# A change to a kernel

A Trainium2 kernel in Tile. Each change is traced through the code before it is run; then its result is given, and at the end why.

## The inputs

From the reference program:

~~~python
D_MODEL = 1024
BATCH = 1
SEQ = 256
DEPTH = 1
HEAD_DIM = 64
Q_BLOCK = 128
A_HEADS = 4
IDX_HEADS = 4
IDX_DIM = 32
DSA_TOPK = 256
B_HEADS = 4
N_NSA_KV = 6
CMP_BLOCK = 32
CMP_STRIDE = 16
CMP_HIDDEN = 256
SLC_BLOCK = 64
SLC_TOPN = 16
WINDOW = 512
FORCE_SCORE = 1e9
C_HEADS = 4
C_VDIM = 2 * HEAD_DIM
N_BUCKETS = 32
MAX_DISTANCE = 128
N_BIAS_HEADS = A_HEADS + B_HEADS + C_HEADS
N_EXPERTS = 32
TOP_K = 4
D_FF = D_MODEL
SWIGLU_LIMIT = 7.0
SWIGLU_ALPHA = 1.702
DN_ALPHA = (2 * DEPTH) ** 0.25
DN_BETA = (8 * DEPTH) ** -0.25
LN_EPS = 1e-5
A_W = A_HEADS * HEAD_DIM
B_W = B_HEADS * HEAD_DIM
C_W = C_HEADS * C_VDIM
IN_SIZES = (A_HEADS * HEAD_DIM, HEAD_DIM, HEAD_DIM,
            IDX_HEADS * IDX_DIM, IDX_DIM, IDX_HEADS,
            B_HEADS * HEAD_DIM, N_NSA_KV * HEAD_DIM, 3 * B_HEADS,
            C_HEADS * 2 * HEAD_DIM, C_HEADS * 2 * HEAD_DIM, C_W,
            3 * D_MODEL)
D_IN = sum(IN_SIZES)
kernel_name = "hybrid_dsa_nsa_diff_moe_deepnorm_adaln"
def setup_inputs(seed: int = 0) -> dict:
    key = jax.random.key(seed)
    ks = jax.random.split(key, 32)
    L, D = DEPTH, D_MODEL
    cmp_in = CMP_BLOCK * HEAD_DIM
    return {
        "x": _normal(ks[0], (BATCH, SEQ, D), 1.0),
        "c": _normal(ks[1], (BATCH, D), 1.0),
        "rel_bias": _normal(ks[2], (N_BUCKETS, N_BIAS_HEADS), 0.5),
        "mod_attn_w": _normal(ks[3], (L, D, 3 * D), 0.1 * D ** -0.5),
        "mod_attn_b": _normal(ks[4], (L, 3 * D), 0.02),
        "w_in": _normal(ks[5], (L, D, D_IN), D ** -0.5),
        "cmp_pos": _normal(ks[6], (L, 2, CMP_BLOCK, HEAD_DIM), 0.1),
        "cmp_w1": _normal(ks[7], (L, 2, cmp_in, CMP_HIDDEN), cmp_in ** -0.5),
        "cmp_w2": _normal(ks[8], (L, 2, CMP_HIDDEN, HEAD_DIM), CMP_HIDDEN ** -0.5),
        "diff_lambda": _normal(ks[9], (L, 4, HEAD_DIM), 0.1),
        "diff_norm_g": 1.0 + _normal(ks[10], (L, C_VDIM), 0.02),
        "w_branch_a": _normal(ks[11], (L, A_W, D), A_W ** -0.5),
        "w_branch_b": _normal(ks[12], (L, B_W, D), B_W ** -0.5),
        "w_branch_c": _normal(ks[13], (L, C_W, D), C_W ** -0.5),
        "w_out": _normal(ks[14], (L, D, D), DN_BETA * D ** -0.5),
        "ln1_g": 1.0 + _normal(ks[15], (L, D), 0.02),
        "ln1_b": _normal(ks[16], (L, D), 0.02),
        "mod_ffn_w": _normal(ks[17], (L, D, 3 * D), 0.1 * D ** -0.5),
        "mod_ffn_b": _normal(ks[18], (L, 3 * D), 0.02),
        "router_w": _normal(ks[19], (L, D, N_EXPERTS), D ** -0.5),
        "router_b": _normal(ks[20], (L, N_EXPERTS), 0.01),
        "exp_w_gu": _normal(ks[21], (L, N_EXPERTS, D, 2 * D_FF), D ** -0.5),
        "exp_b_gu": _normal(ks[22], (L, N_EXPERTS, 2 * D_FF), 0.02),
        "exp_w_down": _normal(ks[23], (L, N_EXPERTS, D_FF, D), DN_BETA * D_FF ** -0.5),
        "exp_b_down": _normal(ks[24], (L, N_EXPERTS, D), 0.02),
        "ln2_g": 1.0 + _normal(ks[25], (L, D), 0.02),
        "ln2_b": _normal(ks[26], (L, D), 0.02),
    }
def setup_inputs(seed=0):
    import zlib
    import numpy as np
    out = dict(_drawn_inputs(seed))
    spreads = {}
    factors = {'cmp_pos': 3.288,
     'diff_lambda': 5.356,
     'diff_norm_g': 6.158,
     'router_b': 4.155,
     'exp_b_gu': 8.0,
     'exp_b_down': 6.38,
     'ln2_g': 2.801,
     'ln2_b': 2.803}
    for name, (base, spread) in spreads.items():
        noise = np.random.default_rng([zlib.crc32(name.encode()), seed]).standard_normal(out[name].shape)
        drawn = base * np.exp(spread * noise) if base else spread * noise
        out[name] = __import__('jax').numpy.asarray(drawn.astype(out[name].dtype))
    for name, factor in factors.items():
        out[name] = (out[name] * factor).astype(out[name].dtype)
    return out
~~~

## The kernel

This version passes the check below. Parts that the changes do not touch are left out, as marked.

~~~python
import math
from contextlib import ExitStack
import numpy as np
import concourse.bass as bass
import concourse.tile as tile
from concourse import mybir
F32 = mybir.dt.float32
F32R = mybir.dt.float32r
I32 = mybir.dt.int32
AF = mybir.ActivationFunctionType
OP = mybir.AluOpType
AX = mybir.AxisListType
S = 256
D = 1024
NE = 32
LAM_INIT = 0.2
ALPHA = 2.0 ** 0.25
EPS = 1e-5
NEG = -1e30
TAKEN = -3e38
# ... lines 21 to 31 stand in the diff
    j = np.arange(128)[None, :]
    parts = [
        ("ident", (p == j)),
        ("upper", (p < j)),
        ("ones", np.ones((128, 128))),
        ("fold16", (p % 16 == np.arange(16)[None, :])),
        ("iota", np.where(j < CAP, j - BIG, 0.0) + 0 * p),
        ("iota64", np.arange(64)[None, :] - BIG + 0 * p),
        ("diag", np.where(j <= p, 0.0, NEG)),
# ... lines 41 to 47 stand in the diff
        ("side", (p // 64 == np.arange(2)[None, :])),
    ]
    first = ("upper", "fold16", "diag", "cmp0", "cmp1", "swap")
    groups = []
    for early in (False, True):
        at, arrays = 0, []
        for name, a in parts:
            if (name in first) == early:
# ... lines 56 to 61 left out
def _buckets():
# ... lines 63 to 65 left out
    nf = np.maximum(n, 1).astype(np.float32)
    large = 16 + (np.log(nf / np.float32(16)) / np.float32(math.log(8.0)) * np.float32(16)).astype(np.int32)
    b = np.where(n < 16, n, np.minimum(large, 31))
    one = np.zeros((33, 384), np.float32)
    one[b[d >= 0], v[d >= 0]] = 1.0
    one[32, d < 0] = NEG
    return one
class Stream:
# ... lines 74 to 80 stand in the diff
        return r
# ... lines 82 to 105 stand in the diff
        self.todo.append((key, get, n, whole))
    def high(self, last):
        while self.highs <= min(last, 2 * len(self.todo) - 1):
            half = self.highs
            u, s = divmod(half, 2)
            key, get, n, whole = self.todo[u]
            if s == 0:
                self.cur = get()
            m = n // 2
            src = self.raw(self.cur[s] if isinstance(self.cur, tuple) else self.cur[:, s * m:(s + 1) * m])[:, :m]
            self.parts[half] = [src, None, None, m]
            self.highs += 1
            if s in whole:
                continue
            hi = self.parts[half][1] = self.rounded()
            self.nc.scalar.activation(hi[:, :m], src, AF.Copy)
    def low(self, last):
        while self.lows <= min(last, self.highs - 1):
            part = self.parts[self.lows]
            src, hi, _, m = part
            self.lows += 1
            if hi is None:
                continue
            part[2] = self.low_slot()
            self.nc.vector.tensor_sub(part[2][:, :m], src, hi[:, :m].bitcast(F32))
# ... lines 131 to 134 left out
    def use(self, key, s):
# ... lines 136 to 138 left out
        src, hi, lo, m = self.parts.pop(h)
# ... lines 140 to 142 left out
def body(tc, A, taps=None):
    nc = tc.nc
    ctx = ExitStack()
    V, ACT, PE, POOL = nc.vector, nc.scalar, nc.tensor, nc.gpsimd
    with ctx:
        wp = ctx.enter_context(tc.tile_pool(name="w", bufs=1))
        cp = ctx.enter_context(tc.tile_pool(name="const", bufs=1))
        psp = ctx.enter_context(tc.tile_pool(name="ps", bufs=8, space=bass.MemoryType.PSUM))
        dp = ctx.enter_context(tc.tile_pool(name="dram", bufs=1, space=bass.MemoryType.DRAM))
        ctx.enter_context(tc.manual_schedule(engines={mybir.EngineType.PE, mybir.EngineType.SP, mybir.EngineType.Pool}))
        W = Stream(nc, wp, 3)
        def ps():
            return psp.tile([128, 512], F32, tag="b", name="b")
        def mm(out, x, w, start, stop, **kw):
            PE.matmul(out, x, w, start=start, stop=stop, skip_group_check=True, **kw)
        def mm3(out, w, xh, xl, start, stop):
            mm(out, w[0], xh, start, False)
            mm(out, w[1], xh, False, False)
            mm(out, w[0], xl, False, stop)
        def mm3b(out, xh, xl, w, start, stop):
# ... lines 163 to 168 stand in the diff
            return (cst1 if early else cst)[:rows, at:at + n]
        eps = cp.tile([128, 1], F32, name="eps")
        V.memset(eps, EPS)
        scol = cp.tile([128, 8], F32, name="scol")
        pp = cp.tile([128, 2, 64], F32, name="pp")
        cnt = cp.tile([128, 32], F32, name="cnt")
        def s8(shape, name, dt=F32):
            return cp.tile(shape, dt, tag="s8", name=name, bufs=6)
        g2d = dp.tile([1, D], F32, name="g2d")
        modd = dp.tile([2, D], F32, name="modd")
        p1 = ExitStack()
        with p1:
            q = p1.enter_context(tc.tile_pool(name="p1", bufs=1))
            def s4(name, shape=(128, D)):
                return q.tile(list(shape), F32, tag="s4", name=name, bufs=9)
# ... lines 184 to 232 left out
            def g1_prepare(k):
# ... lines 234 to 239 left out
                junk = s4("junk")
                for s in (1, 0):
                    V.tensor_tensor_reduce(out=junk, in0=r[s], in1=srow, scale=0.5,
                                           scalar=mb[:, s * 8 + k:s * 8 + k + 1], op0=OP.mult, op1=OP.add,
                                           accum_out=mod[:, s * 8 + k:s * 8 + k + 1])
# ... lines 245 to 255 left out
                )):
                    hi = W.rounded()
                    lo = W.low_slot()
# ... lines 259 to 544 left out
                def half(n):
                    r = W.raw(A["modg"][r0 + n // 2][:, (n % 2) * D:(n % 2 + 1) * D])
                    V.scalar_tensor_tensor(state["a"], r, scol[:, n:n + 1],
                                           state["a"], op0=OP.mult, op1=OP.add)
# ... lines 549 to 554 left out
            def row(i, queue=POOL):
                t = s4("row")
                queue.dma_start(out=t, in_=A["rows"][i].partition_broadcast(128))
                return t
# ... lines 559 to 572 left out
                V.tensor_scalar(R["g2"][:, c], b, 1.0, None, op0=OP.add)
# ... lines 574 to 672 left out
            bias = {1: bias_tile(1), 0: bias_tile(0)}
# ... lines 674 to 706 left out
            def step_of(step):
# ... lines 708 to 726 left out
                def out():
                    nonlocal pending
                    if pending is not None:
                        gate_out(pending)
                        pending = None
# ... lines 732 to 741 left out
                def rows():
# ... lines 743 to 750 left out
                rows()
                product()
                finish()
# ... lines 754 to 761 stand in the diff
                    yb[dq] = [ps(), ps(), ps()]
                w = W.use(("br", dq), s)
                for g, (k0, k1) in enumerate(((0, 2), (2, 4), (4, 8))):
# ... lines 765 to 778 left out
            with tc.manual_schedule(engines={mybir.EngineType.DVE, mybir.EngineType.Activation}):
# ... lines 780 to 793 left out
                for i in range(2):
# ... lines 795 to 797 left out
                    b3 = b.rearrange("p (h t) -> p h t", h=4)
# ... lines 799 to 836 left out
                output(dq - 1)
                merge(dq)
            rest(len(rowtasks))
# ... lines 840 to 862 stand in the diff
            xnT = s8([128, 8, S], "xnT")
            h2 = s8([128, 2, D], "h2")
            x1 = s8([128, 2, D], "x1")
            lgT = s1("lgT", (32, S))
            lgb = ps()
            lg = lgb[:, 0:64].rearrange("p (i e) -> p i e", i=2)
            st, mv, rs = ([sm(f"{n}{i}", (128, w)) for i in range(2)] for n, w in (("st", 2), ("mv", 2), ("rs", 2)))
            halves = (slice(0, 512), slice(512, 1024))
# ... lines 871 to 895 stand in the diff
            def logits(i):
                for k in range(8):
                    mm(lgp[:32, i * 128:(i + 1) * 128], rwg[:, k], xnT[:, k, i * 128:(i + 1) * 128], False, k == 7)
                c = slice(i * 128, (i + 1) * 128)
                ACT.activation(lgT[:, c], lgp[:32, c], AF.Identity, bias=rb)
            def turn_logits(i):
                PE.transpose(lg[:, i], lgT[:, i * 128:(i + 1) * 128], C("ident", 32)[:, 0:32])
            ACT.activation(x1[:, 0, 0:2], eps.to_broadcast([128, 2]), AF.Sqrt)
# ... lines 904 to 910 stand in the diff
            spread(1)
            V.tensor_tensor(rwg, rw, cols[:, 0, :, None].to_broadcast([128, 8, 32]), OP.mult)
            V.tensor_add(rb, rb, lgp[:32, 256:257])
            turn_norm(0)
            norm(1)
# ... lines 916 to 930 stand in the diff
            left = sm("left", (128, 2))
            ex = sm("ex", (128, 2, 32))
            es = sm("es", (128, 2))
            for i in range(2):
                V.max(out=v8[:, i], in_=lg[:, i])
            fourth = v8[:, :, 3:4].to_broadcast([128, 2, 32])
            V.tensor_tensor(ex, lg, v8[:, :, 0:1].to_broadcast([128, 2, 32]), OP.subtract)
# ... lines 938 to 951 left out
            mm(b[:, 64:96], C("ones"), mask[:, 0], True, False)
            mm(b[:, 64:96], C("ones"), mask[:, 1], False, True)
            warm(4)
            V.tensor_mul(ex, ex, mask)
            V.tensor_reduce(es, ex, axis=AX.X, op=OP.add)
            V.reciprocal(es, es)
            V.tensor_tensor(pp[:, :, 32:64], ex, es[:, :, None].to_broadcast([128, 2, 32]), OP.mult)
            V.scalar_tensor_tensor(pp[:, :, 0:32], b[:, 0:64].rearrange("p (i e) -> p i e", i=2), -BIG, mask,
# ... lines 960 to 970 stand in the diff
                    engine.tensor_scalar(sel[:, i], C("iota"), src[:, i, p:p + 1], -float(past), op0=OP.subtract,
# ... lines 972 to 980 stand in the diff
        def at(table, t, f):
            table.setdefault(t, []).append(f)
        def run(table, t):
            for f in table.pop(t, []):
                f()
        class Group:
            def __init__(self, src, members, past=0):
# ... lines 988 to 1000 stand in the diff
                for s, (p, wide) in enumerate(self.members):
                    sel = self.sel[:, :, 128 * s:128 * s + 128]
# ... lines 1003 to 1016 stand in the diff
                        sel = self.sel[:, i, 0:width]
                        if nn == 2:
                            sel = self.sel[:, i].rearrange("p (s j) -> p s j", s=2)[:, :, 0:64]
                        mm(b[:, c * width:(c + 1) * width], tok[:, i, (2 * c2 + c) * 128:(2 * c2 + c + 1) * 128],
                           sel, i == 0, i == 1)
# ... lines 1022 to 1035 stand in the diff
            def slots(self, t):
                n = len(self.members)
                b = ps()
                for s in range(n):
                    for i in range(2):
                        PE.transpose(b[:, s * 256 + i * 128:s * 256 + i * 128 + 128],
                                     self.sel[:, i, s * 128:s * 128 + 128].bitcast(F32), C("ident"))
                at(side, t + 2, lambda: ACT.activation(
                    self.selT[:, 0:n], b[:, 0:n * 256].rearrange("p (s t) -> p s t", s=n), AF.Copy))
            def weights(self, t):
                n = len(self.members)
                b = ps()
                for s, (p, wide) in enumerate(self.members):
                    for i in range(2):
                        mm(b[:, 2 * s:2 * s + 2], self.sel[:, i, s * 128:s * 128 + 128], self.w(i, p), i == 0, i == 1)
                at(side, t + 2, lambda: V.tensor_reduce(self.wsl[:, 0:n], b[:, 0:2 * n].rearrange("p (s r) -> p s r", s=n),
# ... lines 1052 to 1057 stand in the diff
                        run(side, 0)
                self.slots(-2)
                self.weights(-2)
# ... lines 1061 to 1066 stand in the diff
                at(turn, rest + 2, lambda: self.weights(rest + 2))
        acc = []
        class Expert:
            def __init__(self, G, slot, key, pick, t0):
                self.G, self.slot, self.key, self.pick, self.t0 = G, slot, key, pick, t0
                self.gm, self.th, self.act, self.y = {}, {}, {}, {}
            def gate(self, f, v, width, t):
# ... lines 1074 to 1080 left out
            def weigh(self, y):
                wsl = self.G.wsl[:, self.slot:self.slot + 1]
                yh, yl = t2k("yh", 2, F32R), t2k("yl", 1, F32R)
                return (yh, yl, lambda: ACT.activation(yh, y, AF.Copy, scale=wsl),
                        lambda: V.scalar_tensor_tensor(yl, y, wsl, yh.bitcast(F32), op0=OP.mult, op1=OP.subtract))
            def begin_acc(self):
                if not acc:
                    acc.extend([[ps(), ps()], [ps(), ps()]])
        class Wide(Expert):
# ... lines 1090 to 1096 stand in the diff
                        self.b = ps()
# ... lines 1098 to 1107 stand in the diff
                        self.part(f, up, b)
                else:
                    kh, n = divmod(u - 8, 2)
# ... lines 1111 to 1124 stand in the diff
                t = self.t0 + 8 * f + 4 * up + 4
                if not up:
                    return self.gate(f, b, 512, t + 1)
                def finish():
                    gm, up = self.gm[f], self.th[f]
                    V.tensor_scalar(up, b, 7.0, -7.0, op0=OP.min, op1=OP.max)
                    V.scalar_tensor_tensor(gm, up, 1.0, gm, op0=OP.add, op1=OP.mult)
                at(side, t, finish)
                def turned():
# ... lines 1134 to 1142 stand in the diff
                yh, yl, high, low = self.weigh(self.y[n])
# ... lines 1144 to 1154 stand in the diff
                v, odd = divmod(h, 2)
# ... lines 1156 to 1162 stand in the diff
                        self.b = ps()
# ... lines 1164 to 1170 stand in the diff
                        self.part(f, b)
                else:
                    r = v - 8
                    if r == 0:
                        self.y = ps()
                    for k2 in range(2):
                        c = 2 * (r % 2) + k2
# ... lines 1178 to 1182 left out
            def part(self, f, b):
# ... lines 1184 to 1186 left out
                def turned():
# ... lines 1188 to 1200 left out
                    at(side, t + 2, begin)
                    at(side, t + 2, lambda: V.scalar_tensor_tensor(a[:, 0:256], th[:, 0:256], 1.0, gm[:, 0:256],
                                                                   op0=OP.add, op1=OP.mult))
                at(turn, t + 1, turned)
            def leave(self):
                t = self.t0 + 24
                yh, yl, high, low = self.weigh(self.y)
# ... lines 1208 to 1244 stand in the diff
        kcol = mp.tile([128, 2], F32, name="kcol")
# ... lines 1246 to 1262 stand in the diff
        at(turn, 2, lambda: G0.slots(2))
        at(turn, 3, lambda: G0.weights(3))
        def sort_1():
            kj = pq[:, 0]
            V.scalar_tensor_tensor(key, cnt, 32.0, C("key"), op0=OP.mult, op1=OP.add)
            V.scalar_tensor_tensor(kj, key, 1.0, C("id32"), op0=OP.mult, op1=OP.mult, accum_out=kcol[:, 0:1])
# ... lines 1269 to 1279 stand in the diff
            mm(b[0:1, 32:64], kcol[0:32, 0:1], perm[0:32], True, True)
            z = ps()
            for i in range(2):
# ... lines 1283 to 1290 stand in the diff
            for s in range(2):
                b = ps()
                rows = slice(32 * s, 32 * s + 32)
                for i in range(2):
                    mm(b[:, i * 32:i * 32 + 32], ppT[rows, i * 128:(i + 1) * 128], perm[rows], True, True,
                       tile_position=(32 * s, 0))
                def out(s=s, b=b):
                    b = b[:, 0:64].rearrange("p (i e) -> p i e", i=2)
                    if s:
                        half_weights(pqw, b)
                    else:
                        V.tensor_copy(pq, b)
# ... lines 1303 to 1306 left out
        def sort_4():
            bdn = acc_bias[0]
            for i in range(2):
                for n in range(2):
                    mm(acc[i][n], ppT[32:64, i * 128:(i + 1) * 128], bdn[32:64, n * 512:(n + 1) * 512], False, False,
                       tile_position=(32, 0))
        acc_bias = []
        at(first, 35, load_4)
        at(side, 0, sort_1)
        at(turn, 0, sort_2)
        at(turn, 2, sort_3)
# ... lines 1318 to 1382 stand in the diff
            ACT.activation(junk[i], rr[i], AF.Square, bias=mv[i][:, 0:1], accum_out=mv[i][:, 1:2])
            ACT.activation(rs[i][:, 0:1], mv[i][:, 1:2], AF.Sqrt, bias=eps[:], scale=1.0 / D)
        def finish(i, n, queue):
            r = rr[i][:, halves[n]]
            V.scalar_tensor_tensor(r, r, mv[i][:, 0:1], lng[:, halves[n]], op0=OP.add, op1=OP.mult)
            V.scalar_tensor_tensor(r, r, rs[i][:, 0:1], lnb[:, halves[n]], op0=OP.mult, op1=OP.add)
            queue.dma_start(out=A["out"][i][:, halves[n]], in_=r)
# ... lines 1390 to 1397 left out
        ACT.activation(r, r, AF.Identity, bias=rs[0][:, 1:2], scale=rs[0][:, 0:1])
# ... lines 1399 to 1428 left out
    at = np.cumsum([0, 256, 64, 64, 128, 32, 4, 256, 384, 12, 512, 512, 512, 3072])
# ... lines 1430 to 1472 left out
~~~

## The check

Each version is built for the chip and then run in the instruction-level simulator with its race detector on. The run must end, and the outputs must be finite and agree with the reference within bounds. A version can fail by a data race, a semaphore race, a deadlock, NaN or inf, wrong values, a read of memory that it has not written, or a refusal by the build. The simulator fills memory that was never written with NaN and refuses most reads of bytes that still belong to an earlier tile. Tile gives a tile its slot at its first write; tiles of one tag take their slots in the order in which the code first writes them, while other ready work may be reordered; a deadlock over slots is found when the kernel is built.

## Change 1, to the kernel above

~~~diff
--- before.py
+++ after.py
@@ -21,11 +21,13 @@
 BIG = 1000.0
 CAP = 128
 HALF = 64
-WIDE = 9
+FIXED = 2
+WIDE = 8
 RAW_BUFS = 10
 LOW_BUFS = 4
-RAW_MORE = 9
-AHEAD = 3
+RAW_MORE = 11
+PAIRS = 3
+AHEAD = 4
 CONSTS = {}
 def _constants():
     p = np.arange(128)[:, None]
@@ -41,7 +43,7 @@
         ("cmp0", np.where(16 * np.arange(32)[None, :] + 31 <= p, 0.0, NEG)),
         ("cmp1", np.where((16 * np.arange(32)[None, :] + 31 <= p + 128) & (np.arange(32)[None, :] < 15), 0.0, NEG)),
         ("iota32", np.arange(32)[None, :] + 0 * p),
-        ("key", 31 - np.arange(32)[None, :] + np.where(np.arange(32)[None, :] == 0, 1e6, 0) + 0 * p),
+        ("key", 31 - np.arange(32)[None, :] + np.maximum(FIXED - np.arange(32)[None, :], 0) * 1e6 + 0 * p),
         ("swap", (j == (p + 64) % 128)),
         ("id32", (p % 32 == np.arange(32)[None, :])),
         ("row", p),
@@ -74,7 +76,7 @@
     def __init__(self, nc, pool, ahead):
         self.nc, self.pool, self.ahead = nc, pool, ahead
         self.todo, self.highs, self.lows, self.parts, self.at = [], 0, 0, {}, {}
-        self.extra, self.splits, self.subs, self.count = None, 0, 0, 0
+        self.extra, self.big, self.count = None, None, 0
     def raw(self, ap):
         r = self.slot()
         self.nc.sync.dma_start(out=r[:, :ap.shape[-1]], in_=ap)
@@ -82,24 +84,19 @@
     def slot(self):
         if self.extra is None:
             return self.pool.tile([128, 1024], F32, tag="raw", name="raw", bufs=RAW_BUFS)
-        n = self.count % (RAW_BUFS + RAW_MORE)
+        n = self.count % (RAW_BUFS + 4 + LOW_BUFS + RAW_MORE + 2 * PAIRS)
         self.count += 1
-        if n < RAW_BUFS:
-            return self.pool.tile([128, 1024], F32, tag="raw", name="raw", bufs=RAW_BUFS)
-        if n == RAW_BUFS + RAW_MORE - 1:
-            return self.extra.tile([128, 1024], F32, tag="raw3", name="raw", bufs=1)
-        return self.extra.tile([128, 1024], F32, tag="raw2", name="raw", bufs=RAW_MORE - 1)
+        for pool, tag, bufs in ((self.pool, "raw", RAW_BUFS), (self.pool, "hi", 4), (self.pool, "lo", LOW_BUFS),
+                                (self.extra, "raw2", RAW_MORE)):
+            if n < bufs:
+                return pool.tile([128, 1024], F32, tag=tag, name="raw", bufs=bufs)
+            n -= bufs
+        if n % 2 == 0:
+            self.pair = self.big([128, 2, 1024], "raw")
+        return self.pair[:, n % 2]
     def low_slot(self):
-        if self.extra is not None:
-            self.subs += 1
-            if self.subs % (LOW_BUFS + 1) < 1:
-                return self.extra.tile([128, 1024], F32R, tag="lo2", name="lo", bufs=1)
         return self.pool.tile([128, 1024], F32R, tag="lo", name="lo", bufs=LOW_BUFS)
     def rounded(self):
-        if self.extra is not None:
-            self.splits += 1
-            if self.splits % 5 < 1:
-                return self.extra.tile([128, 1024], F32R, tag="hi2", name="hi", bufs=1)
         return self.pool.tile([128, 1024], F32R, tag="hi", name="hi", bufs=4)
     def add(self, key, get, n=2048, whole=()):
         self.at[key] = len(self.todo)
@@ -163,6 +160,17 @@
             mm(out, xh, w[0], start, False)
             mm(out, xh, w[1], False, False)
             mm(out, xl, w[0], False, stop)
+        def add_units(key, half, wide):
+            def get(u):
+                if wide:
+                    return half(u, 0), half(u, 1)
+                if u < 8:
+                    f, r = divmod(u, 4)
+                    return tuple(half(4 * f + 2 * up + r // 2, r % 2) for up in range(2))
+                r = u - 8
+                return tuple(half(8 + 2 * (r // 2) + n, r % 2) for n in range(2))
+            for u in range(12):
+                W.add((key, u), lambda u=u: get(u), whole=(0, 1))
         cst = cp.tile([128, A["cst"].shape[1]], F32, name="cst")
         def C(name, rows=128):
             early, at, n = CONSTS[name]
@@ -754,8 +762,8 @@
             with tc.manual_schedule(engines={mybir.EngineType.DVE, mybir.EngineType.Activation}):
                 for step in range(n_maps + 4):
                     step_of(step)
-            for u in range(12):
-                W.add((0, u), lambda u=u: A["wexp"][0, u])
+            for p in range(FIXED):
+                add_units(p, lambda u, s, p=p: A["wexp"][p, u][:, s * D:(s + 1) * D], False)
             yb, mt = {}, {}
             def branch_half(dq, s):
                 if s == 0:
@@ -840,23 +848,15 @@
             lgp = ps()
             cols = sm("cols", (128, 2, 8))
             rwg = s1("rwg", (128, 8, 32))
-            bgr = s8([128, D], "bgr")
-            bgu = s8([128, D], "bgu", F32R)
-            for s in range(4):
-                nc.sync.dma_start(out=bgr[32 * s:32 * s + 32, :], in_=A["bgu"][s // 2])
-            ACT.activation(bgu, bgr, AF.Copy)
-            for s in (1, 3):
-                r = slice(32 * s, 32 * s + 32)
-                V.tensor_sub(bgu[r], bgr[r], bgu[r].bitcast(F32))
-            R["ln1g"], R["ln1b"] = row(4, nc.sync), row(5, nc.sync)
-            xr = [s4("xr") for _ in range(2)]
+            xr = s8([128, 2, D], "xr")
             for i in range(2):
-                nc.sync.dma_start(out=xr[i], in_=A["x"][i])
+                nc.sync.dma_start(out=xr[:, i], in_=A["x"][i])
             for n, t in enumerate((R["G2"], R["B2"])):
                 POOL.dma_start(out=modd[n:n + 1], in_=t[0:1])
             POOL.dma_start(out=cols, in_=modd.rearrange("n (k p) -> p n k", p=128))
             W.ahead = 1
             output(3)
+            W.high(2 * W.at[0, 0] + RAW_BUFS - 1)
             for k in range(8):
                 mm(lgp[:32, 256:257], rw[:, k], cols[:, 1, k:k + 1], k == 0, k == 7)
             ctx.enter_context(tc.manual_schedule(engines={mybir.EngineType.DVE, mybir.EngineType.Activation}))
@@ -871,25 +871,25 @@
             def add(i, n):
                 r, c = x1[:, i], halves[n]
                 V.tensor_mul(r[:, c], yo[i][n], R["g1h"][:, c])
-                V.scalar_tensor_tensor(r[:, c], xr[i][:, c], ALPHA, r[:, c], op0=OP.mult, op1=OP.add,
+                V.scalar_tensor_tensor(r[:, c], xr[:, i, c], ALPHA, r[:, c], op0=OP.mult, op1=OP.add,
                                        accum_out=st[i][:, n:n + 1])
             def spread(i):
                 V.tensor_scalar(mv[i][:, 0:1], st[i][:, 0:1], st[i][:, 1:2], -1.0 / D, op0=OP.add, op1=OP.mult)
-                ACT.activation(xr[i], x1[:, i], AF.Square, bias=mv[i][:, 0:1], accum_out=mv[i][:, 1:2])
+                ACT.activation(xr[:, i], x1[:, i], AF.Square, bias=mv[i][:, 0:1], accum_out=mv[i][:, 1:2])
                 ACT.activation(rs[i][:, 0:1], mv[i][:, 1:2], AF.Sqrt, bias=eps[:], scale=1.0 / D)
             def norm(i):
                 V.reciprocal(rs[i][:, 0:1], rs[i][:, 0:1])
                 V.tensor_mul(rs[i][:, 1:2], mv[i][:, 0:1], rs[i][:, 0:1])
                 for c in halves:
-                    ACT.activation(xr[i][:, c], x1[:, i, c], AF.Identity, bias=rs[i][:, 1:2], scale=rs[i][:, 0:1])
+                    ACT.activation(xr[:, i, c], x1[:, i, c], AF.Identity, bias=rs[i][:, 1:2], scale=rs[i][:, 0:1])
             def modulate(i):
-                V.tensor_mul(h2[:, i], xr[i], R["G2"])
+                V.tensor_mul(h2[:, i], xr[:, i], R["G2"])
                 V.tensor_add(h2[:, i], h2[:, i], R["B2"])
             def turn_norm(i):
                 for g in range(2):
                     b = ps()
                     for c in range(4):
-                        PE.transpose(b[:, c * 128:(c + 1) * 128], xr[i][:, (4 * g + c) * 128:(4 * g + c + 1) * 128],
+                        PE.transpose(b[:, c * 128:(c + 1) * 128], xr[:, i, (4 * g + c) * 128:(4 * g + c + 1) * 128],
                                      C("ident"))
                     ACT.activation(xnT[:, 4 * g:4 * g + 4, i * 128:(i + 1) * 128],
                                    b.rearrange("p (c t) -> p c t", c=4), AF.Copy)
@@ -904,7 +904,6 @@
             add(0, 0)
             add(0, 1)
             spread(0)
-            W.high(2 * W.at[0, 0] + 1)
             add(1, 0)
             norm(0)
             add(1, 1)
@@ -916,15 +915,10 @@
             modulate(0)
             logits(0)
             turn_norm(1)
-            W.high(2 * W.at[0, 0] + 2)
             turn_logits(0)
             logits(1)
             turn_logits(1)
             modulate(1)
-            W.low(2 * W.at[0, 0] + 1)
-            for i in range(2):
-                POOL.tensor_tensor(x1[:, i], xr[i], R["ln1g"], OP.mult)
-                POOL.tensor_tensor(x1[:, i], x1[:, i], R["ln1b"], OP.add)
             warm(8)
             v8 = sm("v8", (128, 2, 8))
             gt4, eq4, pre, mask = (sm(n, (128, 2, 32)) for n in ("gt4", "eq4", "pre", "mask"))
@@ -960,11 +954,13 @@
                                    op0=OP.add, op1=OP.mult)
             V.tensor_copy(cnt, b[:, 64:96])
         mp = ctx.enter_context(tc.tile_pool(name="moe", bufs=1, reuse_waits="tile"))
-        W.extra, W.subs, W.splits, W.count = mp, 2, 3, 3
+        W.extra, W.big, W.count = mp, s8, RAW_BUFS
         def t2k(name, bufs, dt=F32):
             return mp.tile([128, 512], dt, tag=name, name=name, bufs=bufs)
-        for name, bufs in (("ah", 2), ("al", 2), ("yh", 2)):
-            t2k(name, bufs)
+        bgr = W.slot()
+        bgu = mp.tile([128, D], F32R, name="bgu")
+        for s in range(4):
+            nc.sync.dma_start(out=bgr[32 * s:32 * s + 32, :], in_=A["bgu"][s // 2])
         def choose(sel, src, p, past, engine=POOL):
             for i in range(2):
                 if past:
@@ -972,9 +968,9 @@
                                          op1=OP.is_equal)
                 else:
                     engine.tensor_scalar(sel[:, i], C("iota"), src[:, i, p:p + 1], None, op0=OP.is_equal)
-        def choose_64(sel, src, p):
+        def choose_64(sel, src, p, engine=POOL):
             for i in range(2):
-                POOL.tensor_scalar(sel[:, i].rearrange("p (r j) -> p r j", r=2),
+                engine.tensor_scalar(sel[:, i].rearrange("p (r j) -> p r j", r=2),
                                    C("iota64")[:, None, :].to_broadcast([128, 2, 64]), src[:, i, p:p + 1], None,
                                    op0=OP.is_equal)
         first, side, last, turn = {}, {}, {}, {}
@@ -988,13 +984,13 @@
                 self.src, self.members, self.past = src, members, past
                 self.wide = [s for s, (p, wide) in enumerate(members) if wide]
                 self.narrow = [s for s, (p, wide) in enumerate(members) if not wide]
-                self.X, self.pickN = None, {}
+                self.pickN = {}
+                self.width = 128 * len(self.wide) + 64 * len(self.narrow)
+            def x(self, s):
+                a = 128 * s if s in self.wide else 128 * len(self.wide) + 64 * self.narrow.index(s)
+                return self.X[:, :, a:a + (128 if s in self.wide else 64)]
             def choose(self, engine=POOL):
-                if self.wide and self.X is None:
-                    X = s8([128, 2, 8, 128], "X", F32R)
-                    self.X = [X[:, 0], X[:, 1]]
-                if self.narrow:
-                    self.XN = mp.tile([128, 8, 2, HALF], F32, tag="XN", name="XN", bufs=2)
+                self.X = mp.tile([128, 8, 192], F32, tag="X", name="X", bufs=2)
                 self.sel = mp.tile([128, 2, 256], F32R, tag="sel", name="sel", bufs=1)
                 self.selT = mp.tile([128, 2, 256], F32R, tag="selT", name="selT", bufs=1)
                 self.wsl = mp.tile([128, 2], F32, tag="wsl", name="wsl", bufs=2)
@@ -1003,14 +999,17 @@
                     if wide:
                         choose(sel, self.src, p, self.past, engine)
                     else:
-                        self.pickN[s] = mp.tile([128, 128], F32R, tag="pickN", name="pickN", bufs=4)
-                        POOL.tensor_copy(self.pickN[s].rearrange("p (e s) -> p e s", e=2),
-                                         pick[:, :, p:p + 1].to_broadcast([128, 2, 64]))
-                        choose_64(sel, self.src, p)
+                        choose_64(sel, self.src, p, engine)
+            def biases(self):
+                for s in self.narrow:
+                    p = self.members[s][0]
+                    self.pickN[s] = mp.tile([128, 128], F32R, tag="pickN", name="pickN", bufs=4)
+                    POOL.tensor_copy(self.pickN[s].rearrange("p (e s) -> p e s", e=2),
+                                     pick[:, :, p:p + 1].to_broadcast([128, 2, 64]))
             def gather(self, t, c2, s):
                 tok = (tokh, tokl)[s]
                 nw, nn = len(self.wide), len(self.narrow)
-                width = 128 * nw + 64 * nn
+                width = self.width
                 b = ps()
                 for c in range(2):
                     for i in range(2):
@@ -1022,14 +1021,11 @@
                 bv = b[:, 0:2 * width].rearrange("p (c w) -> p c w", c=2)
                 k = slice(2 * c2, 2 * c2 + 2)
                 def out():
-                    if nw:
-                        ACT.activation(self.X[s][:, k], bv[:, :, 0:128], AF.Copy)
-                    if nn:
-                        x = self.XN[:, k, 0:nn].rearrange("p c m j -> p c (m j)")
-                        if s == 0:
-                            V.tensor_copy(x, bv[:, :, 128 * nw:])
-                        else:
-                            V.tensor_add(x, bv[:, :, 128 * nw:], x)
+                    x = self.X[:, k, 0:width]
+                    if s == 0:
+                        ACT.activation(x, bv, AF.Copy)
+                    else:
+                        V.tensor_add(x, bv, x)
                 at(side, t + 2, out)
             def w(self, i, p):
                 return (pqw if self.src is pq else ppw)[:, i, p]
@@ -1052,6 +1048,7 @@
                                                         axis=AX.X, op=OP.add))
             def now(self):
                 self.choose()
+                self.biases()
                 for c2 in range(4):
                     for s in range(2):
                         self.gather(-2, c2, s)
@@ -1061,6 +1058,7 @@
                 run(side, 0)
             def plan(self, t, gathers, rest):
                 at(side, t, self.choose)
+                at(side, t, self.biases)
                 for n, x in enumerate(gathers):
                     at(turn, x, lambda x=x, n=n: self.gather(x, n // 2, n % 2))
                 at(turn, rest, lambda: self.slots(rest))
@@ -1090,7 +1088,6 @@
             def step(self, h):
                 u, s = divmod(h, 2)
                 w = W.use((self.key, u), s)
-                X = self.G.X
                 if u < 8:
                     c, kh = divmod(u, 2)
                     if kh == 0 and s == 0:
@@ -1098,10 +1095,7 @@
                     b = self.b
                     for k2 in range(2):
                         k = 4 * kh + 2 * s + k2
-                        hi, lo = w(k2 * 512, 512)
-                        mm(b, X[0][:, k], hi, k == 0, False)
-                        mm(b, X[0][:, k], lo, False, False)
-                        mm(b, X[1][:, k], hi, False, False)
+                        mm(b, self.G.x(self.slot)[:, k], w(k2 * 512, 512), k == 0, False)
                     if kh == 1 and s == 1:
                         f, up = divmod(c, 2)
                         mm(b, self.pick[:, up].to_broadcast([128, 128]), bgu[:, f * 512:(f + 1) * 512], False, True)
@@ -1111,14 +1105,9 @@
                     if kh == 0 and s == 0:
                         self.y[n] = ps()
                     y = self.y[n]
-                    ah, al = self.act[kh]
                     for k2 in range(2):
                         a = slice((2 * s + k2) * 128, (2 * s + k2 + 1) * 128)
-                        st, end = (kh, s, k2) == (0, 0, 0), (kh, s, k2) == (1, 1, 1)
-                        hi, lo = w(k2 * 512, 512)
-                        mm(y, ah[:, a], hi, st, False)
-                        mm(y, ah[:, a], lo, False, False)
-                        mm(y, al[:, a], hi, False, end)
+                        mm(y, self.act[kh][:, a], w(k2 * 512, 512), (kh, s, k2) == (0, 0, 0), (kh, s, k2) == (1, 1, 1))
                     if kh == 1 and s == 1:
                         self.leave(n)
             def part(self, f, up, b):
@@ -1134,9 +1123,8 @@
                     z = ps()
                     for j in range(4):
                         PE.transpose(z[:, j * 128:(j + 1) * 128], self.gm[f][:, j * 128:(j + 1) * 128], C("ident"))
-                    ah, al = self.act[f] = t2k("ah", 2, F32R), t2k("al", 2, F32R)
-                    at(first, t + 2, lambda: ACT.activation(ah, z, AF.Copy))
-                    at(last, t + 2, lambda: V.tensor_sub(al, z, ah.bitcast(F32)))
+                    a = self.act[f] = t2k("an", 2)
+                    at(first, t + 2, lambda: ACT.activation(a, z, AF.Copy))
                 at(turn, t + f, turned)
             def leave(self, n):
                 t = self.t0 + 22 + 2 * n
@@ -1144,11 +1132,9 @@
                 at(side, t, high)
                 at(side, t + 1, low)
                 def scatter():
-                    self.begin_acc()
                     for i in range(2):
                         for yy in (yh, yl):
-                            mm(acc[i][n], self.G.selT[:, self.slot, i * 128:(i + 1) * 128], yy,
-                               self.t0 == 0 and self.key == 0 and yy is yh, False)
+                            mm(acc[i][n], self.G.selT[:, self.slot, i * 128:(i + 1) * 128], yy, False, False)
                 at(turn, t + 1, scatter)
         class Narrow(Expert):
             def step(self, h):
@@ -1156,7 +1142,7 @@
                 if not odd:
                     return
                 w = [W.use((self.key, v), s) for s in range(2)]
-                XN = self.G.XN[:, :, self.G.narrow.index(self.slot)]
+                X = self.G.x(self.slot)
                 if v < 8:
                     f, r = divmod(v, 4)
                     if r == 0:
@@ -1164,7 +1150,7 @@
                     b = self.b
                     for k2 in range(2):
                         for e in range(2):
-                            mm(b[64 * e:64 * e + 64], XN[:, 2 * r + k2], w[e](k2 * 512, 512), r + k2 == 0, False,
+                            mm(b[64 * e:64 * e + 64], X[:, 2 * r + k2], w[e](k2 * 512, 512), r + k2 == 0, False,
                                tile_position=(0, 64 * e))
                     if r == 3:
                         mm(b, self.G.pickN[self.slot], bgu[:, f * 512:(f + 1) * 512], False, True)
@@ -1208,37 +1194,37 @@
                 at(side, t, high)
                 at(side, t + 1, low)
                 def scatter():
+                    self.begin_acc()
                     for i in range(2):
                         for yy in (yh, yl):
                             for n in range(2):
                                 rows = slice(64 * n, 64 * n + 64)
                                 mm(acc[i][n], self.G.selT[rows, self.slot, i * 128:(i + 1) * 128],
-                                   yy[rows], False, False, tile_position=(64 * n, 0))
+                                   yy[rows], self.t0 == 0 and yy is yh, False, tile_position=(64 * n, 0))
                 at(turn, t + 1, scatter)
         def sweep(experts, total, base):
             for t in range(total + 2):
                 run(first, t)
-                W.high(base + t + AHEAD + 1)
+                W.high(base + t + AHEAD)
                 run(side, t)
-                W.low(base + t + AHEAD)
                 run(last, t)
                 if t < total:
                     experts[t // 24].step(t % 24)
                 run(turn, t)
-        G0 = Group(pp, [(0, True)])
+        G0 = Group(pp, [(1, False), (0, False)])
         G0.choose(V)
-        W.high(2 * W.at[0, 0] + 4)
-        W.low(2 * W.at[0, 0] + 4)
+        W.high(2 * W.at[0, 0] + AHEAD)
+        ACT.activation(bgu, bgr, AF.Copy)
+        for s in (1, 3):
+            r = slice(32 * s, 32 * s + 32)
+            V.tensor_sub(bgu[r], bgr[r], bgu[r].bitcast(F32))
         for g in range(2):
             b = ps()
             for c in range(4):
                 for i in range(2):
                     mm(b[:, c * 128:(c + 1) * 128], h2[:, i, (4 * g + c) * 128:(4 * g + c + 1) * 128],
-                       G0.sel[:, i, 0:128].bitcast(F32), i == 0, i == 1)
-            b3 = b.rearrange("p (c w) -> p c w", c=4)
-            k = slice(4 * g, 4 * g + 4)
-            ACT.activation(G0.X[0][:, k], b3, AF.Copy)
-            V.tensor_sub(G0.X[1][:, k], b3, G0.X[0][:, k].bitcast(F32))
+                       G0.sel[:, i].bitcast(F32).rearrange("p (s j) -> p s j", s=2)[:, :, 0:64], i == 0, i == 1)
+            ACT.activation(G0.X[:, 4 * g:4 * g + 4, 0:128], b.rearrange("p (c w) -> p c w", c=4), AF.Copy)
         tokh = s8([128, 2, D], "tokh", F32R)
         tokl = s8([128, 2, D], "tokl", F32R)
         key = mp.tile([128, 32], F32, name="key")
@@ -1246,17 +1232,14 @@
         perm = mp.tile([128, 32], F32, name="perm")
         pick = mp.tile([128, 2, 32], F32R, name="pick")
         pqw = mp.tile([128, 2, 32, 2], F32R, name="pqw")
-        ppw = mp.tile([128, 2, 1, 2], F32R, name="ppw")
+        ppw = mp.tile([128, 2, FIXED, 2], F32R, name="ppw")
         def half_weights(w, src):
             V.tensor_scalar(w[:, :, :, 0], src, 0.5, None, op0=OP.mult)
             V.scalar_tensor_tensor(w[:, :, :, 1], src, 0.5, w[:, :, :, 0].bitcast(F32), op0=OP.mult, op1=OP.subtract)
-        one0 = mp.tile([128, 2, 1], F32R, name="one0")
         order = mp.tile([1, 33], I32, name="order")
-        flag = mp.tile([1, 2], F32, name="flag")
+        flag = mp.tile([1, 3], F32, name="flag")
         ppT = mp.tile([64, S], F32, name="ppT")
         pq = mp.tile([128, 2, 32], F32, name="pq")
-        for e in range(2):
-            V.tensor_scalar(one0[:, e], C("id32")[:, 0:1], C("side")[:, e:e + 1], None, op0=OP.mult)
         for i in range(2):
             at(last, 1 + i, lambda i=i: ACT.activation(tokh[:, i], h2[:, i], AF.Copy))
             at(last, 2 + i, lambda i=i: V.tensor_sub(tokl[:, i], h2[:, i], tokh[:, i].bitcast(F32)))
@@ -1269,11 +1252,15 @@
             V.scalar_tensor_tensor(kj, key, kcol[:, 0:1], C("ones")[:, 0:32], op0=OP.is_gt, op1=OP.mult,
                                    accum_out=kcol[:, 1:2])
             V.tensor_scalar(perm, C("iota32"), kcol[:, 1:2], None, op0=OP.is_equal)
-            half_weights(ppw, pp[:, :, 32:33])
+            half_weights(ppw, pp[:, :, 32:32 + FIXED])
             for e in range(2):
                 V.tensor_scalar(pick[:, e], perm, C("side")[:, e:e + 1], None, op0=OP.mult)
             V.tensor_reduce(flag[:, 0:1], cnt[0:1, :], axis=AX.X, op=OP.max)
             V.tensor_scalar(flag[:, 0:1], flag[:, 0:1], float(CAP), None, op0=OP.is_gt)
+            V.tensor_reduce(flag[:, 1:2], cnt[0:1, 0:FIXED], axis=AX.X, op=OP.max)
+            V.tensor_scalar(flag[:, 1:2], flag[:, 1:2], float(HALF), None, op0=OP.is_gt)
+            V.tensor_tensor(flag[:, 0:1], flag[:, 0:1], flag[:, 1:2], OP.max)
+            G0.biases()
         def sort_2():
             b = ps()
             mm(b[0:1, 0:32], C("row", 32), perm[0:32], True, True)
@@ -1283,8 +1270,8 @@
                 PE.transpose(z[:64, i * 128:(i + 1) * 128], pp[:, i], C("ident"))
             def out():
                 V.tensor_copy(order[:, 0:32], b[0:1, 0:32])
-                V.tensor_scalar(flag[:, 1:2], b[0:1, 32 + WIDE:33 + WIDE], 32.0 * (HALF + 1), None, op0=OP.is_ge)
-                V.tensor_tensor(order[:, 32:33], flag[:, 0:1], flag[:, 1:2], OP.max)
+                V.tensor_scalar(flag[:, 2:3], b[0:1, 32 + WIDE:33 + WIDE], 32.0 * (HALF + 1), None, op0=OP.is_ge)
+                V.tensor_tensor(order[:, 32:33], flag[:, 0:1], flag[:, 2:3], OP.max)
                 ACT.activation(ppT, z[:64, 0:256], AF.Copy)
             at(side, 1, out)
         def sort_3():
@@ -1318,65 +1305,83 @@
         at(turn, 39, sort_4)
         def rank_of(p):
             return nc.sync.value_load(order[0:1, p:p + 1], min_val=0, max_val=NE - 1)
-        def add_units(key, p, wide):
+        def add_place(key, p, wide):
             state = {}
-            def get(u):
+            def half(u, s):
                 if "r" not in state:
                     state["r"] = rank_of(p)
-                def half(u, s):
-                    return A["wexp"][bass.ds(state["r"], 1), u][:, :, s * D:(s + 1) * D].rearrange("a p c -> p (a c)")
-                if wide:
-                    return half(u, 0), half(u, 1)
-                if u < 8:
-                    f, r = divmod(u, 4)
-                    return tuple(half(4 * f + 2 * up + r // 2, r % 2) for up in range(2))
-                r = u - 8
-                return tuple(half(8 + 2 * (r // 2) + n, r % 2) for n in range(2))
-            for u in range(12):
-                W.add((key, u), lambda u=u: get(u), whole=() if wide else (0, 1))
-        few = list(range(WIDE, NE))
+                return A["wexp"][bass.ds(state["r"], 1), u][:, :, s * D:(s + 1) * D].rearrange("a p c -> p (a c)")
+            add_units(key, half, wide)
+        few, many = list(range(WIDE, NE)), list(range(FIXED, WIDE))
         groups = [G0]
-        for a in range(1, WIDE):
-            groups.append(Group(pq, [(a, True), (few.pop(0), False)]))
-            groups.append(Group(pq, [(few.pop(0), False) for _ in range(min(2, len(few)))]))
-        places = [(G0, 0)] + [(G, s) for G in groups[1:] for s in reversed(range(len(G.members)))]
-        assert len(places) == NE and not few
+        while few:
+            pair = [(few.pop(0), False), (few.pop(0), False)]
+            groups.append(Group(pq, pair))
+            if many:
+                groups.append(Group(pq, [(many.pop(0), True), (few.pop(0), False)]))
+        places = [(G, s) for G in groups for s in reversed(range(len(G.members)))]
+        assert len(places) == NE and not many
         experts = []
         for n, (G, s) in enumerate(places):
             p, wide = G.members[s]
-            if n:
-                add_units(p, p, wide)
-            experts.append((Wide if wide else Narrow)(G, s, p, one0 if n == 0 else pick[:, :, p:p + 1], 24 * n))
+            if n >= FIXED:
+                add_place(p, p, wide)
+            experts.append((Wide if wide else Narrow)(G, s, p, pick[:, :, p:p + 1], 24 * n))
         for n, (G, s) in enumerate(places):
             nxt = groups.index(G) + 1
             if nxt < len(groups) and s == 0:
                 t = 24 * n
-                if n == 0:
-                    groups[nxt].plan(t + 4, [t + x for x in (6, 8, 10, 12, 14, 16, 18, 20)], t + 29)
-                else:
-                    groups[nxt].plan(t - 4, [t + 1 + 3 * x for x in range(8)], t + 29)
-        sweep(experts, 24 * len(experts), 2 * W.at[0, 0])
-        lnr = s8([128, 2048], "lnr")
-        lng, lnb = lnr[:, :D], lnr[:, D:]
-        nc.sync.dma_start(out=lng, in_=A["rows"][6].partition_broadcast(128))
-        nc.sync.dma_start(out=lnb, in_=A["rows"][7].partition_broadcast(128))
-        g2 = mp.tile([128, D], F32, tag="XN", name="g2", bufs=2)
-        nc.sync.dma_start(out=g2, in_=g2d.partition_broadcast(128))
+                groups[nxt].plan(t - 4, [t + 1 + 3 * x for x in range(8)], t + 29)
+        spread_rows = {}
+        def load_rows():
+            r = spread_rows["in"] = W.slot()
+            nc.sync.dma_start(out=r[0:8], in_=A["rows"])
+            nc.sync.dma_start(out=r[8:9], in_=g2d)
+        def spread_row(j, n):
+            b = ps()
+            mm(b, C("ident", 9)[:, j:j + 1].to_broadcast([9, 128]), spread_rows["in"][0:9, n * 512:(n + 1) * 512],
+               True, True)
+            return b
+        def first_norm(n, j, op):
+            b = spread_row(j, n)
+            def out():
+                for i in range(2):
+                    x = xr[:, i, n * 512:(n + 1) * 512]
+                    V.tensor_tensor(x, x, b, op)
+            return out
+        def keep_row(j, n):
+            b = spread_row(j, n)
+            if n == 0:
+                spread_rows[j] = W.slot()
+            return lambda: ACT.activation(spread_rows[j][:, n * 512:(n + 1) * 512], b, AF.Copy)
+        def plan_rows(t, f, *args):
+            at(turn, t, lambda: at(side, t + 2, f(*args)))
+        end = 24 * len(experts)
+        at(first, 60, load_rows)
+        at(first, end - 30, load_rows)
+        for n in range(2):
+            plan_rows(64 + 4 * n, first_norm, n, 4, OP.mult)
+            plan_rows(66 + 4 * n, first_norm, n, 5, OP.add)
+            for m, j in enumerate((6, 7, 8)):
+                plan_rows(end - 26 + 6 * n + 2 * m, keep_row, j, n)
+        sweep(experts, end, 2 * W.at[0, 0])
+        lng, lnb, g2 = (spread_rows[j] for j in (6, 7, 8))
         more = nc.values_load(order[0:1, 32:33], min_val=0, max_val=1)
         with tc.If(more > 0):
-            for p, past in [(p, CAP) for p in range(8)] + [(p, HALF) for p in range(WIDE, 16)]:
-                add_units(("more", p), p, True)
+            for p, past in ([(p, HALF + n * CAP) for p in range(FIXED) for n in range(2)]
+                            + [(p, CAP) for p in range(FIXED, WIDE)] + [(p, HALF) for p in range(WIDE, 17)]):
+                key = ("more", p, past)
+                add_place(key, p, True)
                 G = Group(pq, [(p, True)], past)
-                G.X = groups[-2].X
                 G.now()
-                sweep([Wide(G, 0, ("more", p), pick[:, :, p:p + 1], 0)], 24, 2 * W.at[("more", p), 0])
+                sweep([Wide(G, 0, key, pick[:, :, p:p + 1], 0)], 24, 2 * W.at[key, 0])
         rr, junk = ([W.slot() for _ in range(2)] for _ in range(2))
         st, mv, rs = ([mp.tile([128, 2], F32, tag=t, name=t, bufs=2) for _ in range(2)] for t in ("st", "mv", "rs"))
         halves = (slice(0, 512), slice(512, 1024))
         def add(i, n):
             r, c = rr[i], halves[n]
             V.tensor_mul(r[:, c], acc[i][n], g2[:, c])
-            V.scalar_tensor_tensor(r[:, c], x1[:, i, c], ALPHA, r[:, c], op0=OP.mult, op1=OP.add,
+            V.scalar_tensor_tensor(r[:, c], xr[:, i, c], ALPHA, r[:, c], op0=OP.mult, op1=OP.add,
                                    accum_out=st[i][:, n:n + 1])
         def spread(i):
             V.tensor_scalar(mv[i][:, 0:1], st[i][:, 0:1], st[i][:, 1:2], -1.0 / D, op0=OP.add, op1=OP.mult)
~~~

### Trace

1. The hunks in order.
 - Constants: FIXED=2, WIDE=8, RAW_MORE=11, PAIRS=3, AHEAD=4; `key` lifts experts 0 and 1.
 - `Stream.slot` rotates over 35 numbers: raw 10, hi 4, lo 4, raw2 11, and six halves of three `s8` pairs.
 - `add_units` moves up; the weights of experts 0 and 1 are queued at fixed addresses, `whole=(0,1)`.
 - `xr` becomes an `s8` tile; `bgr` and `bgu` move out of `s8`; ln1 work leaves POOL.
 - `Group` keeps one F32 `X` [128,8,192]; `biases` is split from `choose`.
 - `Wide` uses plain fp32 operands and tag `an`; `Narrow` opens `acc`.
 - `G0` holds two narrow members; sort flags, places and `more` list change.
 - LN rows are spread by a K=9 matmul; final `add` reads `xr`.

2. Sort keys. For expert 0 the constant is 31+2e6, for expert 1 it is 30+1e6; `cnt*32` is at most 8192. Both are exact in fp32 and exceed all others, so ranks 0 and 1 are experts 0 and 1. `ppw` reads `pp[:, :, 32:34]` unpermuted, which agrees with those ranks, and its shape [128,2,2,2] takes `[:, i, p]` for p of 0 and 1.

3. Order of experts. `places` reverses slots, so `G0` gives slot 1 (p=0), then slot 0 (p=1), matching the queue order of `add_units`. The loop consumes 24 `few`: six rounds of three with one `many` each, then three pairs. The total is 2+24+6=32, so the assertion holds.

4. G0 data. `choose_64` writes both 64-column copies on V. The rhs takes columns 0:64 and 128:192, N=128, four chunks filling 512 columns. X[:, ., 0:128] is written and `x(s)` returns 64*s, the same order. `pickN` is written by `G0.biases()` at the end of `sort_1` (side 0), after `pick`; the first use is r==3, v=3, h=7. Writer before reader.

5. Does the accumulator start correctly? Expert 0 is narrow with t0=0; `leave` gives t=24, scatter at turn 25. For i and n, `yh` has start=True and writes all 128 partitions of `acc[i][n]`, then `yl` adds. n selects another bank, so no start clears a sibling group, by the zero region rule of the Trainium skill's PSUM page. `sort_4` adds at turn 39, and `Wide` never starts. Closed.

6. Do slots run out? `count` starts at 10; `bgr` takes 10 (first hi). Halves 0 to 9 were loaded into raw. Half 10 takes 11, in the middle half h takes h+1, and h+2 once `load_4` has taken its slot at t=35, until `load_rows` at t=60. That takes 66, n=31, the first half of a fresh pair; it is read up to turn 70, and that pair's place is not wanted until about count 101, t near 94. `load_4` is omitted; without its slot this would be the second half of the pair before; either is usable.

7. At the end, `load_rows` at 738 takes 745 (n=10, hi). The kept rows take 751, 754, 757, n=16, 19, 22: one lo and two raw2. That leaves lo with 3 and raw2 with 9 buffers. A narrow step needs two halves together, which still fit. The `more` block adds 19*24=456 halves; rr and junk then fall on n=6..9, raw. A further shift by one would give 7..10, the last of them hi. No tag is exhausted by the persistent rows.

8. `s8` tiles: xr, x1, xnT, h2, tokh, tokl make six. x1 is last read in `norm`, xnT in `logits`, h2 by `tokl` at last 3. Live afterwards are xr, tokh, tokl, plus three pairs: exactly six. The first pair is requested at count 29, half 28, t=24, well after h2's last read. Tile's waits order the reuse.

9. PSUM: four banks remain beside `acc`. `spread_row` holds one bank from turn t to side t+2, the lifetime of a gather bank. Gathers run at 25..46 and from 73; spreads run at 64..72, and at 742..754 after the last gather at 718. So a spread replaces a gather, and adds nothing to the peak at these phases. Before turn 25 `acc` holds nothing, which leaves room for `sort_2`, `sort_3` and `G0.slots`.

10. LN1 spreading. Rows 0:8 come from `A["rows"]` and row 8 from `g2d`, and the matmul reads only 0:9. The one-hot column broadcast gives the row exactly. For n=0 mult is at 64 and add at 66; for n=1, 68 and 70. `modulate` and `turn_norm` read the unscaled `xr` before the sweep on the same traced dependencies. V has one PSUM input, `b`. POOL touches SBUF only, so no rule about PSUM is broken. Row 4, 5 and 6, 7 match the removed loads.

11. Wide operands: X and `an` are F32 and weights are raw F32; k==0 starts, the bias matmul stops. `turned` writes `a` at first t0+10 and t0+18; kh=0 reads from h=16, kh=1 from h=20. Good for both halves. Whether `Narrow` names `an` with the same count stands in omitted lines.

12. Gather for (wide, narrow): width 192, two chunks 384 columns; ACT writes s=0, V adds s=1 with in0 PSUM and in1 SBUF. `x` gives offsets 0 and 128. For two narrows, 0 and 64. Correct.

13. Overflow: FIXED over 64 raises flag 1; `more` covers 64..320 by two blocks. Ranks 8 to 16 past 64: sixteen experts over 64 would need 1040 of 1024 assignments, so rank 17 needs nothing. The new keys include `past`, so they are distinct.

14. Space: X adds 12288-8192=4096 and bgu 4096; removing ah and al frees 8192; raw2 has eleven buffers in place of eight raw2, raw3, lo2 and hi2. The sum is near zero if `an` already existed; the total cannot be formed.

15. `W.low` is no longer called in the sweep. Every MoE part has `hi` None, so no low part is needed; the earlier streams finish before.

16. Weighing: no fault follows from the printed lines. The riskiest new access is the persistent rows and pairs in the shared rotation, closed by the counts in steps 6 to 8. A space or tag surprise remains possible in omitted lines. The forecast is a pass.

Verdict before the run: it passes the check (chance of passing: 75 in 100).

### Result

The version deadlocked.

~~~text
DeadlockException: Deadlock detected!
Tile raw_9580 (needed by I-9287, BassTileConditionalBlock from kernel.py::1370) is waiting for a slot of tag 's8' of pool 'const' (bufs=6); only 3 of that tag's slots are held (by tokh_3286, tokl_3287, xr_3056), but this control-flow block can't start until as many are free as its body uses.
If the tiles on a line above must be live at the same time, raise bufs= for their tag or give some of them another tag.
  line 1474, in kernel: with _tile.TileContext(nc) as tc:
~~~

## Trying a fix

The message says the conditional block needs an `s8` slot for a `raw` tile, while `tokh`, `tokl` and `xr` hold three of six. Steps 7 and 8 counted the rotation as one stream, but the block under `tc.If(more > 0)` must have its slots free before it starts. Its `add_place` halves go through `Stream.slot`, whose new branch `self.pair = self.big([128, 2, 1024], "raw")` draws on `s8`. `xr` cannot leave first, because the final `add` reads it after the block. Likely the same slip stands behind it: by step 7 the kept rows `lng`, `lnb` and `g2` hold one `lo` and two `raw2` slots, tags the block also rotates through. One repair is to give the block a tag that nothing holds across it: `raw`, which `slot` already has as a path.

~~~diff
--- before.py
+++ after.py
@@ -83,5 +83,5 @@
         return r
     def slot(self):
-        if self.extra is None:
+        if self.big is None:
             return self.pool.tile([128, 1024], F32, tag="raw", name="raw", bufs=RAW_BUFS)
         n = self.count % (RAW_BUFS + 4 + LOW_BUFS + RAW_MORE + 2 * PAIRS)
@@ -1367,4 +1367,5 @@
         sweep(experts, end, 2 * W.at[0, 0])
         lng, lnb, g2 = (spread_rows[j] for j in (6, 7, 8))
+        W.big = None
         more = nc.values_load(order[0:1, 32:33], min_val=0, max_val=1)
         with tc.If(more > 0):
~~~

`big` is set together with `extra`, so the main sweep keeps its rotation. The block and the later `rr` and `junk` take only `raw`, ten slots against a lookahead of four halves. The second `load_rows` tile, at place 10, is last read before the sweep ends. The kept rows, at places 16, 19 and 22, lie in tags the block no longer asks for. No space is added. The remaining risk is a fault that the deadlock hid. Chance of passing: 77 in 100.

The patched version passed the check.

The patched version passes; it was not run on a chip. The run confirms that the deadlock goes once the block draws weights from `raw` alone. It does not show that `lo` or `raw2` would have stopped the build. The patch cures the fault, and gives up the wider rotation inside the block and for `rr` and `junk`. Dropping only `2 * PAIRS` from the count in `slot` there would take away the `s8` demand as well, but would leave the block drawing on `lo` and `raw2`; that was not run.

## Why change 1 failed

The deciding rule comes from the message: a control-flow block cannot start until as many slots of a tag are free as its body uses. How the build counts that need is not printed.

Before the change the block drew no tile of this tag: `slot` rotated over `raw`, `raw2` and `raw3`, and `G.X = groups[-2].X` reused an earlier tile. The rows held across it lay in `s8` and `XN`, which it did not draw from.

On a chip. The build stops while the instructions are being ordered, so no program exists and nothing reaches a chip.

The trace in hindsight. Step 8 went wrong at "exactly six" and "Tile's waits order the reuse". That count serves the unrolled sweep, where a pair may wait for an earlier one to be released. It was carried over to `tc.If`, whose slots must be free before the block starts.

Step 7 counted the block's 456 halves, but used them only to place `rr` and `junk`. Thirteen turns of 35 and one half more, at three pairs a turn, give 39 requests for pair tiles; set beside an `xr` that the later `add` reads, they would have pointed to the conflict.

Step 7's "No tag is exhausted" left a second gap: the kept rows hold one `lo` and two `raw2` slots across a block that rotated over both tags. Whether these would have stopped the build alone was not run. In the patched version the block takes weights from neither. Step 16 repeated the slip when it called the rows and pairs "closed by the counts in steps 6 to 8": those counts do not set the block's demand against the slots free at its start.

To carry over. When a change makes a Tile control-flow block draw on a tag, look for tiles of that tag that stay live across its start and so leave it fewer slots than its body uses; reuse that works in unrolled code does not show that the block can start.
